# A change to a kernel

A Trainium2 kernel in raw Bass. Each change is traced through the code before it is run; then its result is given, and at the end why.

## The inputs

From the reference program:

~~~python
D_MODEL = 1024
BATCH = 1
SEQ = 1024
DEPTH = 2
CHUNK = 64
N_META = 16
Q_BLOCK = 128
A_HEADS = 4
A_DH = 64
A_DV = 2 * A_DH
A_QK = A_HEADS * 2 * A_DH
A_W = A_HEADS * A_DV
B_HEADS = 8
B_DH = 64
B_W = B_HEADS * B_DH
EVEN_W = A_W + B_W
EVEN_SPLITS = (A_QK, A_QK, A_W, A_W, B_W, B_W, B_W, B_W)
EVEN_IN = 2 * A_QK + 2 * A_W + 4 * B_W
C_HEADS = 8
C_NOPE = 128
C_ROPE = 64
C_DV = 128
C_QK = C_NOPE + C_ROPE
Q_LORA = 512
KV_LORA = 256
C_W = C_HEADS * C_DV
ODD_SPLITS = (Q_LORA, KV_LORA, C_ROPE, C_W)
ODD_IN = Q_LORA + KV_LORA + C_ROPE + C_W
ROPE_THETA = 10000.0
LN_EPS = 1e-5
RMS_EPS = 1e-6
ALPHA = (2.0 * DEPTH) ** 0.25
BETA = (8.0 * DEPTH) ** -0.25
N_EVEN = (DEPTH + 1) // 2
N_ODD = DEPTH // 2
kernel_name = "hybrid_diff_stickbreak_mla_streaming"
_drawn_inputs = setup_inputs
def setup_inputs(seed: int = 0) -> dict:
    key = jax.random.key(seed)
    k = jax.random.split(key, 18)
    n = jax.random.normal
    f32 = jnp.float32
    return {
        "x": n(k[0], (BATCH, SEQ, D_MODEL), f32),
        "meta": n(k[1], (N_META, D_MODEL), f32),
        "ln_g": 1.0 + 0.02 * n(k[2], (DEPTH, D_MODEL), f32),
        "ln_b": 0.02 * n(k[3], (DEPTH, D_MODEL), f32),
        "ev_w_in": n(k[4], (N_EVEN, D_MODEL, EVEN_IN), f32) * D_MODEL ** -0.5,
        "ev_w_out": n(k[5], (N_EVEN, EVEN_W, D_MODEL), f32) * (EVEN_W ** -0.5 * BETA),
        "ev_lam_q1": 0.1 * n(k[6], (N_EVEN, A_DH), f32),
        "ev_lam_k1": 0.1 * n(k[7], (N_EVEN, A_DH), f32),
        "ev_lam_q2": 0.1 * n(k[8], (N_EVEN, A_DH), f32),
        "ev_lam_k2": 0.1 * n(k[9], (N_EVEN, A_DH), f32),
        "ev_subln": 1.0 + 0.02 * n(k[10], (N_EVEN, A_DV), f32),
        "od_w_in": n(k[11], (N_ODD, D_MODEL, ODD_IN), f32) * D_MODEL ** -0.5,
        "od_q_norm": 1.0 + 0.02 * n(k[12], (N_ODD, Q_LORA), f32),
        "od_w_uq": n(k[13], (N_ODD, Q_LORA, C_HEADS * C_QK), f32) * Q_LORA ** -0.5,
        "od_kv_norm": 1.0 + 0.02 * n(k[14], (N_ODD, KV_LORA), f32),
        "od_w_ukv": n(k[15], (N_ODD, KV_LORA, C_HEADS * (C_NOPE + C_DV)), f32) * KV_LORA ** -0.5,
        "od_w_out": n(k[16], (N_ODD, C_W, D_MODEL), f32) * (C_W ** -0.5 * BETA),
    }
def setup_inputs(seed=0):
    import zlib
    import numpy as np
    out = dict(_drawn_inputs(seed))
    spreads = {}
    factors = {'meta': 4.227,
     'ev_lam_q1': 64.0,
     'ev_lam_k1': 6.28,
     'ev_lam_q2': 4.479,
     'ev_lam_k2': 8.0,
     'ev_subln': 8.0,
     'od_q_norm': 8.0,
     'od_w_uq': 2.98,
     'od_kv_norm': 8.0}
    for name, (base, spread) in spreads.items():
        noise = np.random.default_rng([zlib.crc32(name.encode()), seed]).standard_normal(out[name].shape)
        drawn = base * np.exp(spread * noise) if base else spread * noise
        out[name] = jnp.asarray(drawn.astype(out[name].dtype))
    for name, factor in factors.items():
        out[name] = (out[name] * factor).astype(out[name].dtype)
    return out
~~~

## The kernel

This version passes the check below. Parts that the changes do not touch are left out, as marked.

~~~python
import concourse.bass as bass
from concourse import mybir
from collections import namedtuple
from contextlib import ExitStack
import math
import numpy as np
F32 = mybir.dt.float32
F32R = mybir.dt.float32r
BF16 = mybir.dt.bfloat16
F16 = mybir.dt.float16
ALU = mybir.AluOpType
ACT = mybir.ActivationFunctionType
AX_X = mybir.AxisListType.X
META, SEQ, D = 16, 1024, 1024
TOK = META + SEQ
KD = D // 128
# ... lines 17 to 19 left out
NB = SEQ // 128
A_UNITS, B_UNITS, HEADS = 4, 4, 8
UNITS = A_UNITS + B_UNITS
# ... lines 23 to 34 left out
META_Q = NB
# ... lines 36 to 46 left out
def turns_of(blocks):
    if blocks == [META_Q]:
        return [[0]]
    top = blocks[-1] + 1
    return [[0]] + [[a, a + 1] for a in range(1, top, 2)]
# ... lines 52 to 78 left out
GROUPS, TSTEPS = make_groups()
GROUP_STEPS = {g: [t for t in range(len(TSTEPS)) if TSTEPS[t][0] == g] for g in range(len(GROUPS))}
# ... lines 81 to 85 left out
def unit_groups(layer, u):
    return [g for g in range(len(GROUPS)) if GROUPS[g][0] == layer and GROUPS[g][2] == u]
# ... lines 88 to 96 left out
def before_attention(layer):
# ... lines 98 to 105 left out
    for n, (gate, (kind, c, j)) in enumerate(zip(gates, sums)):
        out += [gate, ("LP", kind, c, j)] + [("LS", *s) for s in sums[n + 2:n + 3]]
        if left:
            out.append(left.pop(0))
        if j == LAT_TILES[kind] - 1:
            out.append(("LQ", kind, c))
            left += [("LR", kind, c)] + [("LM", kind, c, k) for k in range(0, LAT_TILES[kind], 2)]
    for gate in gates[len(sums):]:
# ... lines 114 to 116 left out
def in_attention(layer):
    if layer == 0:
        out = proj("q0", 0)[1:]
        for u in range(UNITS):
            k, v, q = (proj(kind, u + 1) if u + 1 < UNITS else [] for kind in ("k0", "v0", "q0"))
# ... lines 122 to 128 left out
BEFORE, WITHIN = [before_attention(n) for n in range(2)], [in_attention(n) for n in range(2)]
PROJ = [s for s in BEFORE[0] + WITHIN[0] + BEFORE[1] + WITHIN[1] if s[0] == "P"]
TILES = [[s[1:3] for s in BEFORE[n] + WITHIN[n] if s[0] == "P" and s[1] != "rms0" and s[3] == 0] for n in range(2)]
O_STEPS = [("O", 0, b) for b in [META_Q] + list(range(NB))] + [("O", 1, b) for b in range(NB)]
O_AT = {s: n for n, s in enumerate(O_STEPS)}
WEIGHTS = TILES[0] + [("y", n) for n in range(NB + 1)] + TILES[1] + [("y", n) for n in range(NB + 1, 2 * NB + 1)]
# ... lines 135 to 141 stand in the diff
RANK = {"pe": "SXTVp", "act": "TSEYQPW", "dve": "PTSMCYFWO", "pool": "CDGQVWO", "sp": "FLO"}
class Lines:
    def __init__(self, banks, table):
        self.table = table
        self.lines, self.ended, self.turns, self.turned = {}, {}, [], {}
# ... lines 147 to 149 left out
    def put(self, engine, line, step, ns, after=(), tail=0, table=None):
        self.lines.setdefault((engine, line), []).append((step, ns, [k for k in after if k], tail, table))
# ... lines 152 to 161 left out
    def run(self):
        while True:
            best = None
            for engine in RANK:
                heads = []
                for rank, line in enumerate(RANK[engine]):
                    steps = self.lines.get((engine, line))
                    at = self.begins(engine, line, steps[0][2]) if steps else None
                    if at is not None:
                        at += self.load(steps[0][4])
                        heads.append((at, rank, line))
                if heads:
                    first = min(heads)[0] + NEAR[engine]
                    at, rank, line = min((h for h in heads if h[0] <= first), key=lambda h: h[1])
# ... lines 176 to 179 left out
            at, engine, line = best
# ... lines 181 to 193 left out
def weave(layer):
    L = Lines(len(TURN_BANKS[layer]), "exp" if layer else None)
# ... lines 196 to 198 left out
    within = WITHIN[layer]
    banks = SCORE_BANKS[layer]
    t0 = s_steps[0][1]
    def last_score(u, c):
        c0, w = CHUNKS[c]
        mine = [s for g in unit_groups(layer, u) for s in score_steps(g) if query_cols(TSTEPS[s[1]][1])[0] < c0 + w]
        return "pe", mine[-1]
# ... lines 206 to 221 left out
        after = [freed(s_steps[n - len(banks)])] if n >= len(banks) else []
# ... lines 223 to 252 left out
    for g in groups:
# ... lines 254 to 273 left out
        if kind == "B":
# ... lines 275 to 278 left out
            if head:
                L.put("pool", "G", y, 700, [("dve", y), evacuated(("P", "g0", u, min(chunk_of(i) for i in blocks))),
                                            evacuated(("P", "g0", u, max(chunk_of(i) for i in blocks)))], 70)
                if u < UNITS - 1:
                    L.put("sp", "F", y, 65, [("pool", y)], 2500)
                    stored.append(y)
# ... lines 285 to 290 left out
        if kind == "A" and g == unit_groups(0, u)[-1]:
# ... lines 292 to 295 left out
        if kind == "C" and g == unit_groups(1, u)[-1] and u + 1 < HEADS:
            L.put("sp", "F", ("L", u + 1), 65, [("dve", y)], 4500)
    n0 = WEIGHT_AT[TILES[layer][-1]] + 1
    first_w = WEIGHT_AT[next(s[1:3] for s in within if s[1] != "rms0" and s[3] == 0)]
    first_split = first_w + 1
    def weight(n):
        kind, u = WEIGHTS[n]
        slot_of = WEIGHTS[n - 2]
        end = ("P", *slot_of, 2) if slot_of[0] != "y" else O_STEPS[slot_of[1]]
        done = [("pe", end)] if end in within or end in FILLS[layer] else []
        stored = []
        if kind == "y":
            stored = [("sp", ("Y", unit_groups(layer, UNITS - 2)[-1]))]
        if n >= first_w + 2:
            L.put("sp", "L", ("LW", n), 65, ([("pool", ("V" if slot_of[0] == "y" else "W", n - 2))] if n - 2 >= first_split else []) + stored, 6500 if kind == "y" and layer else 4500)
        kt = KT_OF.get(kind, KD)
        L.put("pool", "W", ("W", n), 430 * kt, ([("sp", ("LW", n))] if n >= first_w + 2 else []) + done, 70)
        if kind == "y":
            last = ("Y", group_of(layer, O_STEPS[u][2]))
            L.put("pool", "V", ("V", n), 700, [("pool", ("W", n)), ("dve" if layer else "pool", last)], 70)
    for n in range(first_split, n0 + (4 if layer else 2)):
# ... lines 317 to 326 stand in the diff
            L.put("pool", "O", wo, 2400, [("act", wo)], 70)
    if layer == 0:
        for k in range(3):
            v = ("VT", 0, 0, k)
            L.put("pe", "V", v, 330, [], 170)
            L.put_turned(v, ("act", "T", v, 430, [("pe", v)], 100), ("dve", "T", v, 480, [("act", v)], 90))
    first_o = O_STEPS[layer * (NB + 1)]
    turn = {s: n for n, s in enumerate(within)}
    for s in within:
        _, kind, u, c = s
        c0, w = CHUNKS[c]
        before = [read(within[turn[s] - 2])] if turn[s] >= 2 else []
# ... lines 339 to 342 left out
        else:
            if c == 0:
                ready = [("pool", ("W", WEIGHT_AT[kind, u]))] if WEIGHT_AT[kind, u] >= first_split else []
            if kind in ("k0", "kn") and u >= 2:
                end = [last_score(u - 2, 2)]
            if kind in ("q0", "qn", "qr") and u >= 1:
                end = [last_score(u - 1, c)]
# ... lines 350 to 357 left out
        if kind not in NO_HI:
            wait = []
            if kind == "g0" and c == 0 and u >= 1:
                wait = [("dve", ("P", "rms0", u - 1, 2)) if u - 1 < A_UNITS else ("pool", ("Y", unit_groups(0, u - 1)[-1]))]
            if kind == "qr":
                older = [r for r in within[:turn[s]] if r[1] == "qr"]
# ... lines 364 to 378 left out
        if kind in ("v0", "vn") and c == 2:
            old = unit_groups(layer, u - 2)[-1] if u >= 2 else None
            gone = ("pe", ("X", old, len(turns_of(GROUPS[old][4])) - 1)) if old is not None else None
            ready = ("dve", s)
            if layer == 0 and u >= A_UNITS:
                free = ("dve", ("F", u - 2)) if u < A_UNITS + 2 else None
                L.put("pool", "D", ("D", u), 2900, [ready, free, ("pe", ("VT", 0, u - 1, 2))], 70)
                ready = ("pool", ("D", u))
            for k in range(3):
                v = ("VT", layer, u, k)
                L.put("pe", "V", v, 330, [ready], 170)
                L.put_turned(v, ("act", "T", v, 430, [("pe", v), gone], 100), ("dve", "T", v, 480, [("act", v)], 90))
    o_ready = [("pool", ("V", WEIGHT_AT["y", O_AT[first_o]])), evacuated(within[-1])]
    o_ready += [(WO_OWNER[k], ("WO", layer, k)) for k in range(KD)]
    for n, o in enumerate(FILLS[layer]):
        if n:
            o_ready = [("pool", ("V", WEIGHT_AT["y", O_AT[o]])), *[freed(x) for x in s_steps[-3:]]]
        if n > 1:
            o_ready.append(("dve", ("OA", *FILLS[layer][n - 2][1:])))
        for j in range(6 * KD):
            L.put("pe", "p", o if j == 6 * KD - 1 else (*o, j), 232, o_ready, 170)
        if layer:
            L.put("sp", "O", o, 200, [last_score(HEADS - 2, 2), ("pool", ("V", n0))], 5000)
            L.put("dve", "O", ("OA", *o[1:]), 2700, [("pe", o), ("sp", o)], 90)
    return L
def make_orders():
    order = {e: [] for e in RANK}
    def every(step, *engines):
        for e in engines or order:
            order[e].append(step)
    def projected(s):
        if s[0] == "P" and s[1] != "rms0" and s[3] == 0:
            n = WEIGHT_AT[s[1:3]]
            every(("LW", n + 2), "sp")
            every(("W", n + 1), "pool")
        every(s)
    for layer in range(2):
# ... lines 416 to 418 left out
        else:
            for s in O_STEPS[:NB + 1]:
                every(("OA", *s[1:]), "dve")
                every(s, *[e for e in order if e != "pe" or s not in FILLS[0]])
# ... lines 423 to 455 left out
S_CHUNK = {}
# ... lines 457 to 477 left out
T_TURN, RING, _t, _r = {}, {}, 0, 0
# ... lines 479 to 485 left out
        RING[_s[1], _s[2]] = _r
# ... lines 487 to 499 left out
B_GROUPS = [g for g in range(len(GROUPS)) if GROUPS[g][1] == "B"]
GATED = {g: n + 1 for n, g in enumerate(g for g in B_GROUPS if GROUPS[g][3] == 1)}
# ... lines 502 to 513 left out
def trunk_kernel(nc, ht, x, meta, w0, wo0, w1, wuq_n, wuq_r, wukv, wo1, lng, lnb, lam, subln,
                 qnorm, kvnorm, dist, masks, eyeb, rope, out):
    yd = nc.dram_tensor("y_scratch", (2, UNITS, 128, TOK), F32, kind="Internal").ap()
    gd = nc.dram_tensor("gate_scratch", (HEADS, 128, TOK), F32, kind="Internal").ap()
    hd = nc.dram_tensor("h1_scratch", (SEQ, D), F32, kind="Internal").ap()
    ctx = ExitStack()
    with ctx:
        def sem(name):
            return ctx.enter_context(nc.semaphore(name))
        def sb(name, shape, dt, where=ctx):
            return where.enter_context(nc.sbuf_tensor(name, shape, dt))
        with ExitStack() as st:
            big = sb("big", [128, 2, KD, TOK], F32R, st)
        woraw = sb("woraw", [128, 2, KD, TOK], F32)
        wraw = sb("wraw", [128, 2, KD * 128], F32)
        wsp = sb("wsp", [128, 2, 2, KD, 128], F32R)
# ... lines 530 to 533 left out
        stat = sb("stat", [128, 4, 16], F32)
        small = sb("small", [128, 64], F32)
        lamv = sb("lamv", [128, 4, DH], F32)
        eps = sb("eps", [128, 2], F32)
        rmsg = sb("rmsg", [128, 8], F32)
# ... lines 539 to 548 stand in the diff
        distt = sb("distt", [128, TOK], F16, st)
# ... lines 550 to 559 stand in the diff
        st2 = ExitStack()
        xres = sb("xres", [128, 2, D], F32, st2)
        res = sb("res", [128, 2, D], F32, st2)
        lngb = sb("lngb", [128, 2, D], F32, st2)
        st2.close()
        st2 = ExitStack()
        lraw = sb("lraw", [128, QL_T + KVL_T, TOK], F32, st2)
        gtmp = sb("gtmp", [128, 2, TOK], F32, st2)
        st2.close()
        st.close()
        st = ExitStack()
        kh = sb("kh", [128, 2, 2, TOK], F32R, st)
        qh = sb("qh", [128, 2, TOK], F32R, st)
        qpe = sb("qpe", [128, 2, 2, TOK], F32R, st)
        vtok1 = sb("vtok1", [128, 2, 2, 9, 128], F32R, st)
        vt1 = sb("vt1", [128, TOK], F32, st)
        gate1 = sb("gate1", [128, TOK], F32, st)
        ot1 = sb("ot1", [128, TOK], F32, st)
        ring1 = sb("ring1", [128, NRING, 2, 512], F32R, st)
        pb1 = sb("pb1", [128, 2, 2, TOK], F32, st)
        ropet = sb("ropet", [128, 2, TOK], F32, st)
        kpe = sb("kpe", [128, TOK], F32R, st)
        rtmp = sb("rtmp", [128, 2, 352], F32, st)
        lsq = rtmp
        st.close()
        st = ExitStack()
        xres1 = sb("xres1", [128, 2, D], F32, st)
        sb("pad_to_qpe", [128, 6 * TOK - 2 * D], F32, st)
        res1 = sb("res1", [128, 2, D], F32, st)
        sb("pad_to_ropet", [128, 4 * TOK - 2 * D + 4 * 9 * 128 + 3 * TOK + NRING * 1024 + 4 * TOK], F32, st)
        lngb1 = sb("lngb1", [128, 2, D], F32, st)
        st.close()
# ... lines 592 to 594 left out
        L0T = dict(ring=ring, pb=pb, vtok=vtok, vt=vt, gate=gate, ot=ot)
        L1T = dict(ring=ring1, pb=pb1, vtok=vtok1, vt=vt1, gate=gate1, ot=ot1)
        def bufs(layer):
            return L1T if layer else L0T
        names = """consts const_pool x_in_0 x_in_1 x_in_2 x_in_3 x_in_4 x_in_5 x_hi x_split
            w_raw_0 w_raw_1 w_ready y_split wo_hi wo_split_pool wo_split_dve
            wo_in_0 wo_in_1 wo_in_2 wo_in_3 wo_in_4 wo_in_5 wo_in_6 wo_in_7 proj_done proj_hi proj_evac proj_read rms_log rms_inverse q_copied lat_sq lat_sum lat_root lat_norm lat_split
            s_done s_free_dve s_free_act max_ready exp_done inverted v_cleared v_stepped y_gated p_ready_dve p_ready_pool
            tr_done tr_hi tr_lo pv_done o_tmp o_evac sq_done unit_done y_stored_0 y_stored_1
            g_stored_0 g_stored_1 g_loaded lam_exp rope_in lnp_in res_in_0 res_in_1
# ... lines 605 to 610 stand in the diff
            return bank[2 * ((n - (NB + 1) * (n > NB)) % 2) + half]
        def slot(name, n):
            return S[f"{name}_{n % 2}"]
        def arrived(eng, name, n):
            eng.wait_ge(slot(name, n), 16 * (n // 2 + 1))
        def all_arrived(eng, name, count):
            for n in range(max(count - 2, 0), count):
                arrived(eng, name, n)
        block = ctx.enter_context(nc.Block())
        lo_hi = lambda ap: ap.bitcast(F32)
# ... lines 621 to 642 left out
        LAST0 = last_turn("g0", UNITS - 1)
        LAST1 = last_turn("qn", HEADS - 1)
        def last_store(layer):
            return STORE_AT["Y", unit_groups(layer, UNITS - 2)[-1]]
        def group_cols(g):
            blocks = GROUPS[g][4]
            return (0, META) if blocks == [META_Q] else (META + 128 * blocks[0], 256)
        @block.sync
        def _(sp):
            def weights(upto):
                while issued[0] <= min(upto, len(WEIGHTS) - 1):
# ... lines 654 to 657 left out
                    if kind == "y":
                        _, layer, b = O_STEPS[u]
# ... lines 660 to 662 left out
                        dst = wraw[:, n % 2, 0:(KD - 1) * 128].rearrange("p (k c) -> p k c", k=KD - 1)
                        src = yd[layer, 0:KD - 1, :, c0:c0 + 128].rearrange("u p c -> p u c")
                    else:
                        dst, src = wraw[:, n % 2, 0:KT_OF[kind] * 128], w_src(kind, u)
# ... lines 667 to 679 stand in the diff
                sp.dma_start(xin[:, k0:k0 + KD // 2, c0:c0 + w], ht[:, k0:k0 + KD // 2, c0:c0 + w])\
                    .then_inc(S[f"x_in_{n}"], 16)
            sp.dma_start(eyebf[:, :], eyeb).then_inc(S["consts"], 16)
            sp.dma_start(mask[:, :, :], masks).then_inc(S["consts"], 16)
# ... lines 684 to 689 left out
            for s in ORDER["sp"]:
                if s[0] == "LW":
                    weights(s[1])
                if s[0] == "WL":
                    out_weight(*s[1:])
                if s[0] == "P":
                    if s == ("P", "cq", 0, 0):
                        sp.wait_ge(S["tr_lo"], T_TURN[("O", 0, NB - 1), 1] + 1)
                        all_arrived(sp, "h_stored", NB)
# ... lines 699 to 702 left out
                if s in STORE_AT:
                    if s[0] == "F":
                        u = s[1]
                        sp.wait_ge(S["unit_done"], u + 1)
                        dst, src = yd[0, u], ot[:, :]
                    else:
                        layer, kind, u, head, _ = GROUPS[s[1]]
                        c0, w = group_cols(s[1])
                        if kind == "B":
                            sp.wait_ge(S["y_gated"], GATED[s[1]])
# ... lines 713 to 716 left out
                if s[0] == "L":
                    if s[1] == 0:
                        all_arrived(sp, "g_stored", HEADS)
                    else:
                        sp.wait_ge(S["o_evac"], unit_groups(1, s[1] - 1)[-1] + 1)
                    sp.dma_start(gate1[:, :], gd[s[1]]).then_inc(S["g_loaded"], 16)
                if s[0] == "O" and O_AT[s] in (0, NB + 1):
# ... lines 724 to 726 left out
                    else:
                        sp.wait_ge(S["o_evac"], unit_groups(0, UNITS - 1)[-1] + 1)
                    g_, b_ = (lngb1 if layer else lngb)[:, 0, :], (lngb1 if layer else lngb)[:, 1, :]
                    sp.dma_start(g_, lng[layer:layer + 1, :].to_broadcast([128, D])).then_inc(S["lnp_in"], 16)
                    sp.dma_start(b_, lnb[layer:layer + 1, :].to_broadcast([128, D])).then_inc(S["lnp_in"], 16)
                if s[0] == "O":
# ... lines 733 to 740 left out
                    elif layer:
                        sp.wait_ge(S["s_done"], S_CHUNK[GROUP_STEPS[unit_groups(1, HEADS - 2)[-1]][-1], 0, 2] + 1)
# ... lines 743 to 749 left out
        def _(pool):
# ... lines 751 to 765 left out
            def split_weights(upto):
                while split_[0] <= min(upto, len(WEIGHTS) - 1):
# ... lines 768 to 770 left out
                    kt, i = KT_OF.get(kind, KD - 1), STATIONARY.index((kind, u))
                    if i >= 2:
# ... lines 773 to 775 left out
                        else:
                            pool.wait_ge(S["proj_done"], last_turn(*before) + 1)
# ... lines 778 to 786 left out
            def split_last(n):
                _, layer, b = O_STEPS[n]
# ... lines 789 to 792 left out
                else:
                    pool.wait_ge(S["y_gated"], GATED[g])
                w = META if b == META_Q else 128
                split(wsp[:, slot_, 0, KD - 1, 0:w], wsp[:, slot_, 1, KD - 1, 0:w], bufs(layer)["ot"][:, c0:c0 + w])\
                    .then_inc(S["w_ready"], 1)
# ... lines 798 to 804 stand in the diff
                if layer == 0:
                    pool.wait_ge(S["x_split"], len(X_PIECES))
                else:
                    pool.wait_ge(S["proj_done"], last_turn("g1", HEADS - 1) + 1)
                    arrived(pool, "g_stored", HEADS - 2)
                    arrived(pool, "g_stored", HEADS - 1)
                for part in range(2):
                    ins = nc.gpsimd.tensor_scalar(bufs(layer)["vtok"][:, :, part, 0, :],
# ... lines 813 to 817 left out
            def copy_queries(s):
# ... lines 819 to 829 left out
                if gated[0]:
                    pool.wait_ge(S["y_gated"], gated[0])
                q = qst if kind == "q0" else qpe
                for m in range(2):
                    a, b = (0, 64) if kind == "q0" or m == 0 else (64, 0)
                    ins = nc.gpsimd.tensor_scalar(q[b:b + 64, m, :, cc], lo_hi(q[a:a + 64, m, :, cc]), 1.0, 1.0,
# ... lines 836 to 840 left out
            def step_values(u):
# ... lines 842 to 845 left out
                if u > A_UNITS + 1:
                    pool.wait_ge(S["o_evac"], unit_groups(0, u - 2)[-1] + 1)
# ... lines 848 to 857 left out
            def gate_group(g):
# ... lines 859 to 863 left out
                nc.gpsimd.tensor_tensor(ot[:, c0:c0 + w], ot[:, c0:c0 + w], gate[:, c0:c0 + w], ALU.mult)\
                    .then_inc(S["y_gated"], 1)
# ... lines 866 to 934 left out
        def _(act):
            A = nc.scalar.activation
            def split_x():
                for n, (k0, c0, w) in enumerate(X_PIECES):
                    act.wait_ge(S[f"x_in_{n}"], 16)
                    ks = slice(k0, k0 + KD // 2)
                    A(big[:, 0, ks, c0:c0 + w], xin[:, ks, c0:c0 + w], ACT.Copy).then_inc(S["x_hi"], 1)
# ... lines 942 to 955 left out
            def evacuate(s):
# ... lines 957 to 963 left out
                act.wait_ge(S["proj_done"], turn + 1)
# ... lines 965 to 970 left out
                elif kind == "g0":
                    if c == 0 and u >= 1:
                        if u - 1 < A_UNITS:
                            act.wait_ge(S["proj_evac"], last_turn("rms0", u - 1) + 1)
                        else:
                            act.wait_ge(S["y_gated"], GATED[unit_groups(0, u - 1)[-1]])
# ... lines 977 to 984 left out
                elif kind in ("kpe", "qr"):
# ... lines 986 to 990 left out
                    for z in range(4):
                        a = 32 * (z ^ 1)
                        ins = A(rtmp[32 * z:32 * z + 32, 0, 0:w], src[a:a + 32, 0:w], ACT.Copy)
                elif kind == "kn":
                    ins = A(kh[:, u % 2, 0, cc], src[:, 0:w], ACT.Copy)
                elif kind == "qn":
                    ins = A(qh[:, 0, cc], src[:, 0:w], ACT.Copy)
                ins.then_inc(S["proj_hi"], 1)
            def mean_log(s):
                _, _, u, c = s
                c0, w = CHUNKS[c]
                act.wait_ge(S["proj_done"], PTURN[s] + 1)
                A(sq[:, c0:c0 + w], bank[TURN_BANK[s]][:, 0:w], ACT.Ln, bias=eps[:, 0:1], scale=1.0 / 128)\
                    .then_inc(S["rms_log"], 1)
            def inverse_root(u):
                act.wait_ge(S["rms_log"], len(CHUNKS) * (u + 1))
# ... lines 1007 to 1013 stand in the diff
                    g = unit_groups(layer, u - 2)[-1]
                    act.wait_ge(S["pv_done"], RING[g, len(turns_of(GROUPS[g][4])) - 1] + 1)
                if k == 0 and u == 0:
                    act.wait_ge(S["v_cleared"], layer + 1)
                act.wait_ge(S["tr_done"], T_TURN[s] + 1)
                for dst, _, src in v_parts(s, 0):
                    ins = A(dst, src, ACT.Copy)
                ins.then_inc(S["tr_hi"], 1)
            def sigmoids(t, c):
                g, i, slot = TSTEPS[t]
                if GROUPS[g][1] != "B":
                    return
                rows = META if i == META_Q else 128
# ... lines 1027 to 1029 left out
                b = S_CHUNK[t, 0, c]
                act.wait_ge(S["s_done"], b + 1)
                src = bank[S_BANK[b]][0:rows, 0:w]
                A(tb[0:rows, t // 2 % 2, t % 2, c0:c0 + w], src, ACT.Sigmoid, scale=-SCALE64).then_inc(S["s_free_act"], 1)
            def exps(t, m):
                g, i, slot = TSTEPS[t]
                layer, kind, u, head, _ = GROUPS[g]
# ... lines 1037 to 1039 left out
                rows = META if i == META_Q else 128
# ... lines 1041 to 1054 left out
            def turned_weights(g, k):
# ... lines 1056 to 1058 left out
                if r >= NRING:
                    act.wait_ge(S["pv_done"], r - NRING + 1)
                act.wait_ge(S["tr_done"], t + 1)
                A(R[0:rows, r % NRING, 0, 0:w], bank[T_BANK[t]][0:rows, 0:w], ACT.Copy).then_inc(S["tr_hi"], 1)
            def output(g):
# ... lines 1064 to 1067 left out
                act.wait_ge(S["pv_done"], RING[g, len(turns_of(blocks)) - 1] + 1)
                act.wait_ge(S["o_evac"], g)
                A(otmp[:, 0:w], PO[64:128, 0:w], ACT.Copy).then_inc(S["o_tmp"], 1)
# ... lines 1071 to 1078 left out
            def store_block(s):
# ... lines 1080 to 1085 left out
                act.dma_start(dst[128 * b:128 * b + 128, :], (res1 if layer else res)[:, n % 2, :])\
                    .then_inc(slot("h_stored", NB * layer + b), 16)
            def turned_h(s):
                b = s[2]
                c0, w = query_cols(b)
                for k in range(2):
                    t = T_TURN[s, k]
                    act.wait_ge(S["tr_done"], t + 1)
                    A(h1t[:, 0, 4 * k:4 * k + 4, c0:c0 + w],
                      bank[T_BANK[t]][:, :].rearrange("p (j c) -> p j c", j=4)[:, :, 0:w], ACT.Copy).then_inc(S["tr_hi"], 1)
# ... lines 1096 to 1100 left out
            for s in ORDER["act"]:
# ... lines 1102 to 1123 left out
                elif s[0] == "SQ":
                    act.wait_ge(S["o_evac"], unit_groups(0, s[1])[-1] + 1)
# ... lines 1126 to 1129 left out
                    A(sq[:, :], ot[:, :], ACT.Square).then_inc(S["sq_done"], 1)
# ... lines 1131 to 1143 left out
        def _(dve):
# ... lines 1145 to 1162 left out
            def split_x():
                for n, (k0, c0, w) in enumerate(X_PIECES):
                    dve.wait_ge(S["x_hi"], n + 1)
                    ks = slice(k0, k0 + KD // 2)
                    V.tensor_tensor(big[:, 1, ks, c0:c0 + w], xin[:, ks, c0:c0 + w], lo_hi(big[:, 0, ks, c0:c0 + w]),
                                    ALU.subtract).then_inc(S["x_split"], 1)
# ... lines 1169 to 1174 left out
            def evacuate(s):
# ... lines 1176 to 1180 left out
                if kind in NO_HI + ("rms0",):
                    dve.wait_ge(S["proj_done"], turn + 1)
# ... lines 1183 to 1249 left out
            def scores(t, m, c):
# ... lines 1251 to 1261 left out
                dve.wait_ge(S["s_done"], b + 1)
# ... lines 1263 to 1273 left out
            def maxima(t, m):
# ... lines 1275 to 1281 left out
                if kind == "A":
                    dve.wait_ge(S["s_free_dve"], S_FREED[S_CHUNK[t, m, n - 1]])
# ... lines 1284 to 1293 left out
            def weights(t):
# ... lines 1295 to 1310 left out
                elif kind == "B":
                    dve.wait_ge(S["s_free_act"], S_FREED[S_CHUNK[t, 0, len(chunks) - 1]])
# ... lines 1313 to 1315 left out
                else:
                    dve.wait_ge(S["s_free_act"], S_FREED[S_CHUNK[t, 0, len(chunks) - 1]])
# ... lines 1318 to 1322 left out
            def turned_weights(g, k):
# ... lines 1324 to 1327 left out
                V.tensor_tensor(R[0:rows, r % NRING, 1, 0:w], bank[T_BANK[t]][0:rows, 0:w],
                                lo_hi(R[0:rows, r % NRING, 0, 0:w]), ALU.subtract).then_inc(S["tr_lo"], 1)
            def output(g):
                layer, kind, u, head, blocks = GROUPS[g]
                B = bufs(layer)
                c0, w = group_cols(g)
                O = B["ot"]
                if kind == "A":
                    if u >= 1 and g == unit_groups(0, u)[0]:
                        arrived(dve, "y_stored", STORE_AT["F", u - 1])
                    dve.wait_ge(S["pv_done"], RING[g, len(turns_of(blocks)) - 1] + 1)
                    V.tensor_copy(O[:, c0:c0 + w], PO[:, 0:w]).then_inc(S["o_evac"], 1)
# ... lines 1340 to 1342 left out
                if kind == "B":
                    n = STORE_AT["Y", g - 9 - head] + 2 if u == UNITS - 1 else STORE_AT["Y", g + 1 - head]
                    arrived(dve, "y_stored", n - 2)
                    if g == unit_groups(0, A_UNITS)[0]:
# ... lines 1347 to 1349 left out
                    for i in blocks:
                        q0, rows_ = query_cols(i)
                        at = slice(q0 - c0, q0 - c0 + (META if i == META_Q else 128))
                        last = 0 if i == META_Q else i + 1
                        ins = V.scalar_tensor_tensor(out=O[rows, c0 + at.start:c0 + at.stop], in0=PO[0:64, at],
                                                     scalar=vlast[:, u % 2, head, last:last + 1], in1=otmp[:, at],
                                                     op0=ALU.add, op1=ALU.add)
                    ins.then_inc(S["o_evac"], 1)
                else:
                    dve.wait_ge(S["g_loaded"], 16 * (u + 1))
                    dve.wait_ge(S["pv_done"], RING[g, len(turns_of(blocks)) - 1] + 1)
# ... lines 1361 to 1367 stand in the diff
                dve.wait_ge(S["proj_evac"], last_turn("rms0", u) + 1)
                dve.wait_ge(S["rms_inverse"], u + 1)
                V.tensor_tensor(ot[:, :], ot[:, :], sq[:, :], ALU.mult).then_inc(S["unit_done"], 1)
            def add_block(s):
                _, layer, b = s
                n = O_AT[s]
                rows = META if b == META_Q else 128
# ... lines 1375 to 1378 left out
                if n - (NB + 1) * layer >= 2:
                    before = O_STEPS[n - 2]
                    if before[2] != META_Q:
                        arrived(dve, "h_stored", NB * layer + before[2])
# ... lines 1383 to 1394 left out
            def norm_block(s):
                _, layer, b = s
                n = O_AT[s]
                rows = META if b == META_Q else 128
# ... lines 1399 to 1410 left out
            def turned_h(s):
                b = s[2]
                c0, w = query_cols(b)
                for k in range(2):
                    t = T_TURN[s, k]
                    dve.wait_ge(S["tr_hi"], t + 1)
                    V.tensor_tensor(h1t[:, 1, 4 * k:4 * k + 4, c0:c0 + w],
                                    bank[T_BANK[t]][:, :].rearrange("p (j c) -> p j c", j=4)[:, :, 0:w],
                                    lo_hi(h1t[:, 0, 4 * k:4 * k + 4, c0:c0 + w]), ALU.subtract).then_inc(S["tr_lo"], 1)
# ... lines 1420 to 1457 left out
        def _(pe):
# ... lines 1459 to 1468 left out
            def project(s):
# ... lines 1470 to 1476 left out
                if kind == "cq" and u == 0:
                    pe.wait_ge(S["tr_lo"], T_TURN[("O", 0, (c0 + w - 1 - META) // 128), 1] + 1)
                bank_free(s)
                if (kind, u, c) == ("cq", 0, 0):
                    pe.wait_ge(S["y_evac"], NB - 1)
# ... lines 1482 to 1484 left out
                for k in range(kt):
                    if turn < len(CHUNKS) and k % (KD // 2) == 0:
                        pe.wait_ge(S["x_split"], 2 * turn + k // (KD // 2) + 1)
                    for a, b in ((0, 0), (0, 1), (1, 0)):
# ... lines 1489 to 1491 left out
                        if last:
                            ins.then_inc(S["proj_done"], 1)
                        else:
                            yield
            def norm_sum(s):
# ... lines 1497 to 1500 left out
                mm(bank[TURN_BANK[s]][:, 0:w], ones[:, :], sq[:, c0:c0 + w], start=True, stop=True)\
                    .then_inc(S["proj_done"], 1)
# ... lines 1503 to 1527 left out
            def scores(t, m, c):
# ... lines 1529 to 1556 left out
                ins.then_inc(S["s_done"], 1)
            def turn_weights(g, k):
# ... lines 1559 to 1566 left out
                at = 0
# ... lines 1568 to 1577 left out
            def product(g, k):
                layer, kind, u, head, blocks = GROUPS[g]
                B = bufs(layer)
                turns = turns_of(blocks)
                w_all = META if blocks == [META_Q] else 256
                t, r = T_TURN[g, k], RING[g, k]
# ... lines 1584 to 1586 left out
                if k == 0 and g == unit_groups(layer, u)[0]:
                    pe.wait_ge(S["tr_lo"], T_TURN["VT", layer, u, 2] + 1)
                for part in (0, 1):
                    if part == 1:
                        pe.wait_ge(S["tr_lo"], t + 1)
                    at = 0
                    for tile in turns[k]:
                        wide = w_all if (tile == 0 or tile <= blocks[0] + 1) else 128
                        o0 = w_all - wide
                        rows = META if blocks == [META_Q] else 128
                        v = B["vtok"]
# ... lines 1598 to 1601 left out
                        for j, l in enumerate(prods):
                            ins = mm(PO[:, o0:o0 + wide], l, B["ring"][0:rows, r % NRING, part, at:at + wide],
                                     start=(k == 0 and tile == turns[0][0] and part == 0 and j == 0),
                                     stop=(k == len(turns) - 1 and tile == turns[k][-1] and part == 1))
                        at += wide
                ins.then_inc(S["pv_done"], 1)
            def out_block(s):
                _, layer, b = s[:3]
                n = O_AT[s[:3]]
                pe.wait_ge(S["w_ready"], WEIGHT_AT["y", n] + 1)
                if n in (0, NB + 1):
                    for owner in ("pool", "dve"):
                        pe.wait_ge(S["wo_split_" + owner], WO_OWNER.count(owner) * (layer + 1))
                if n > (NB + 1) * layer + 1:
                    pe.wait_ge(S["y_evac"], n - 1)
                elif n in (0, NB + 1):
                    pe.wait_ge(S["proj_evac"], (LAST1 if layer else LAST0) + 1)
                else:
                    for b_ in (-1, -2, -3):
                        x_ = len(S_OWNER) + b_ if layer else S_CHUNK[FIRST_C, 0, 0] + b_
                        pe.wait_ge(S["s_free_" + S_OWNER[x_]], S_FREED[x_])
                for half in range(2):
                    dst = out_bank(n, half)
                    for k in range(KD):
                        for a, c in ((0, 0), (0, 1), (1, 0)):
                            last = half == 1 and k == KD - 1 and a == 1
                            ins = mm(dst[:, :], wsp[:, SLOT["y", n], a, k, :], wok[:, c, k, 512 * half:512 * half + 512],
                                     start=(k == 0 and a == 0 and c == 0), stop=(k == KD - 1 and a == 1))
                            if last:
                                ins.then_inc(S["y_done"], 1)
                            else:
                                yield
            def turn_h(s):
                _, layer, b = s
                n = O_AT[s]
                rows = META if b == META_Q else 128
                pe.wait_ge(S["h_ready"], n + 1)
                for k in range(2):
                    t = T_TURN[s, k]
                    pe.wait_ge(S["tr_lo"], T_BEFORE[t] + 1)
                    for j in range(4):
                        ins = nc.tensor.transpose(bank[T_BANK[t]][:, 128 * j:128 * j + rows],
                                                  res[0:rows, n % 2, 128 * (4 * k + j):128 * (4 * k + j) + 128],
                                                  eye[0:rows, 0:rows])
                    ins.then_inc(S["tr_done"], 1)
            waiting = []
            ahead = None
            for s in ORDER["pe"]:
# ... lines 1650 to 1668 left out
                elif s[0] == "X":
                    product(*s[1:])
                elif s[0] == "O":
# ... lines 1672 to 1679 left out
                    if s[1] == 0:
                        if waiting:
                            turn_h(waiting.pop())
                        waiting.append(s)
                elif s[0] == "OT":
                    turn_h(waiting.pop())
def kernel(**inputs):
# ... lines 1687 to 1713 left out
    wo0 = a["ev_w_out"][0].reshape(KD, 128, D).transpose(1, 0, 2)
    wo1 = a["od_w_out"][0].reshape(KD, 128, D).transpose(1, 0, 2)
# ... lines 1716 to 1726 left out
    arrays = dict(ht=ht, x=a["x"][0], meta=a["meta"], w0=w0, w1=w1, wuq_n=wuq_n, wuq_r=wuq_r, wukv=wukv,
                  wo0=wo0, wo1=wo1, lng=a["ln_g"], lnb=a["ln_b"], lam=lam, subln=a["ev_subln"].reshape(128, 1),
# ... lines 1729 to 1741 left out
~~~

## The check

Each version is built for the chip and then run in the instruction-level simulator with its race detector on. The run must end, and the outputs must be finite and agree with the reference within bounds. A version can fail by a data race, a semaphore race, a deadlock, NaN or inf, wrong values, a read of memory that it has not written, or a refusal by the build. The simulator fills memory that was never written with NaN and refuses most reads of bytes that still belong to an earlier tile.

## Change 1, to the kernel above

~~~diff
--- before.py
+++ after.py
@@ -135,7 +135,8 @@
 WEIGHT_AT = {s: n for n, s in enumerate(WEIGHTS)}
 STATIONARY = WEIGHTS
 WO_ORDER = [list(range(KD)), [6, 7, 4, 5, 0, 1, 2, 3]]
-FILLS = [O_STEPS[:1], O_STEPS[NB + 1:NB + 1 + 2]]
+EARLY_WO = 4
+FILLS = [O_STEPS[:2], O_STEPS[NB + 1:NB + 1 + 2]]
 WO_OWNER = ["dve" if k % 3 == 1 else "pool" for k in range(KD)]
 TABLE_NS = 1283
 NEAR = {"pe": 0, "act": 0, "dve": 0, "pool": 0, "sp": 0}
@@ -317,10 +318,14 @@
         weight(n)
     for at, k in enumerate(WO_ORDER[layer]):
         gone = ("pe", within[-1]) if layer == 0 or k < QL_T else ("pe", ("P", "vn", HEADS - 1, 2)) if k < QL_T + KVL_T else None
+        pre_x = unit_groups(0, UNITS - 2)[-1]
+        pre_x = ("pe", ("X", pre_x, len(turns_of(GROUPS[pre_x][4])) - 1))
+        if layer == 0 and k < EARLY_WO:
+            gone = last_score(UNITS - 2, 2) if k < 2 else pre_x
         y_in = ("sp", ("LW", n0 + 1)) if layer and k < QL_T else None
-        L.put("sp", "O", ("WL", layer, k), 65, [gone, y_in], 4000 + (1900 * at if layer == 0 else 2200 * max(at - 3, 0)))
+        L.put("sp", "O", ("WL", layer, k), 65, [gone, y_in], 4000 + (1900 * max(at - 3, 0) if layer == 0 else 2200 * max(at - 3, 0)))
         wo = ("WO", layer, k)
-        L.put("act", "W", wo, 950, [("sp", ("WL", layer, k))], 100)
+        L.put("act", "W", wo, 950, [("sp", ("WL", layer, k)), ("pe", within[-1]) if layer == 0 else None], 100)
         if WO_OWNER[k] == "dve":
             L.put("dve", "W", wo, 1250, [("act", wo)], 90)
         else:
@@ -539,10 +544,11 @@
         wok = big[:, :, :, 0:D]
         st = ExitStack()
         kst = sb("kst", [128, 2, 2, TOK], F32R, st)
+        ot = sb("ot", [128, TOK], F32, st)
+        vtok = sb("vtok", [128, 2, 2, 9, 128], F32R, st)
         qst = sb("qst", [128, 2, 2, TOK], F32R, st)
         vt = sb("vt", [128, TOK], F32, st)
         gate = sb("gate", [128, TOK], F32, st)
-        ot = sb("ot", [128, TOK], F32, st)
         sq = sb("sq", [128, TOK], F32, st)
         otmp = sb("otmp", [64, 256], F32, st)
         vlast = sb("vlast", [64, 2, 2, NB + 1], F32, st)
@@ -550,10 +556,14 @@
         st2 = ExitStack()
         xin = sb("xin", [128, KD, TOK], F32, st2)
         st2.close()
-        vtok = sb("vtok", [128, 2, 2, 9, 128], F32R, st)
         ring = sb("ring", [128, NRING, 2, 512], F32R, st)
         tb = sb("tb", [128, 2, 2, TOK], F32, st)
         pb = sb("pb", [128, 2, 2, TOK], F32, st)
+        st.close()
+        st = ExitStack()
+        pre = [sb("pre_keys", [128, 2, D], F32, st)]
+        sb("pad_to_values", [128, 5 * TOK - 2 * D], F32, st)
+        pre.append(sb("pre_values", [128, 2, D], F32, st))
         st.close()
         st = ExitStack()
         h1t = sb("h1t", [128, 2, KD, TOK], F32R, st)
@@ -605,6 +615,8 @@
             y_done y_evac ln_stats ln_root h_ready h_stored_0 h_stored_1
             act_step dve_step pool_step""".split()
         S = {n: sem(n) for n in names}
+        def raw_out(layer, k):
+            return pre[k // 2][:, k % 2, :] if layer == 0 and k < EARLY_WO else woraw[:, 1, k, 0:D]
         def out_bank(n, half):
             if n == NB:
                 return bank[(4, 7)[half]]
@@ -667,13 +679,18 @@
                     sp.dma_start(dst, src).then_inc(slot("w_raw", n), 16)
                     issued[0] += 1
             def out_weight(layer, k):
+                if layer == 0 and k == 0:
+                    sp.wait_ge(S["s_done"], S_CHUNK[GROUP_STEPS[unit_groups(0, UNITS - 2)[-1]][-1], 0, 2] + 1)
+                if layer == 0 and k == 2:
+                    g = unit_groups(0, UNITS - 2)[-1]
+                    sp.wait_ge(S["pv_done"], RING[g, len(turns_of(GROUPS[g][4])) - 1] + 1)
                 if layer and k == QL_T + KVL_T:
                     sp.wait_ge(S["y_done"], NB + 1)
                 if layer and k == QL_T:
                     sp.wait_ge(S["proj_done"], last_turn("vn", HEADS - 1) + 1)
-                if k == 0:
+                if k == (0 if layer else EARLY_WO):
                     sp.wait_ge(S["proj_done"], (LAST1 if layer else LAST0) + 1)
-                sp.dma_start(woraw[:, 1, k, 0:D], (wo1 if layer else wo0)[:, k, :]).then_inc(S[f"wo_in_{k}"], 16)
+                sp.dma_start(raw_out(layer, k), (wo1 if layer else wo0)[:, k, :]).then_inc(S[f"wo_in_{k}"], 16)
             issued = [0]
             weights(0)
             for n, (k0, c0, w) in enumerate(X_PIECES):
@@ -798,7 +815,7 @@
                 ready_[0] += 1
             def out_weight(layer, k):
                 pool.wait_ge(S["wo_hi"], KD * layer + WO_ORDER[layer].index(k) + 1)
-                nc.gpsimd.tensor_tensor(wok[:, 1, k, :], woraw[:, 1, k, 0:D], lo_hi(wok[:, 0, k, :]), ALU.subtract)\
+                nc.gpsimd.tensor_tensor(wok[:, 1, k, :], raw_out(layer, k), lo_hi(wok[:, 0, k, :]), ALU.subtract)\
                     .then_inc(S["wo_split_pool"], 1)
                 split_out[0] += 1
             def clear_meta_values(layer):
@@ -1007,7 +1024,9 @@
                 A(sq[:, :], sq[:, :], ACT.Exp, scale=-0.5).then_inc(S["rms_inverse"], 1)
             def out_weight(layer, k):
                 act.wait_ge(S[f"wo_in_{k}"], 16 * (layer + 1))
-                A(wok[:, 0, k, :], woraw[:, 1, k, 0:D], ACT.Copy).then_inc(S["wo_hi"], 1)
+                if layer == 0 and k == 0:
+                    act.wait_ge(S["proj_done"], LAST0 + 1)
+                A(wok[:, 0, k, :], raw_out(layer, k), ACT.Copy).then_inc(S["wo_hi"], 1)
             def turned_v(s):
                 _, layer, u, k = s
                 if k == 0 and u >= 2:
@@ -1361,7 +1380,7 @@
                     V.tensor_tensor(O[:, c0:c0 + w], PO[:, 0:w], gate1[:, c0:c0 + w], ALU.mult).then_inc(S["o_evac"], 1)
             def out_weight(layer, k):
                 dve.wait_ge(S["wo_hi"], KD * layer + WO_ORDER[layer].index(k) + 1)
-                V.tensor_tensor(wok[:, 1, k, :], woraw[:, 1, k, 0:D], lo_hi(wok[:, 0, k, :]), ALU.subtract)\
+                V.tensor_tensor(wok[:, 1, k, :], raw_out(layer, k), lo_hi(wok[:, 0, k, :]), ALU.subtract)\
                     .then_inc(S["wo_split_dve"], 1)
             def gated(s):
                 u = s[1]
~~~

### Trace

1. The diff, hunk by hunk.
   - Constants: `EARLY_WO = 4`, and `FILLS[0]` grows from one output block to two (meta and block 0).
   - `weave`: `WL` steps 0 to 3 of layer 0 depend on unit 6's last score or last product. The act step `WO` gains a dependence on the last projection.
   - Layout: `ot` and `vtok` move up behind `kst`. New `pre_keys` and `pre_values` are laid over the start of the region.
   - `raw_out` picks the raw tile.
   - SP `out_weight` gets two waits and moves the `LAST0` wait to k = 4.
   - Pool, act and DVE read `raw_out`. Act waits on `proj_done` at k = 0.

2. Layout in fp32 words, with TOK = 1040.
   - New order: `kst` 0-4160, `ot` 4160-5200, `vtok` 5200-9808, `qst` 9808-13968, `vt` to 15008, `gate` to 16048, `sq` to 17088, `otmp` to 17344, `vlast` to 17380, `distt` (fp16, 520 words) 17384-17904, then `ring`, `tb`, `pb`.
   - Before, `vtok` stood at 13296-17904, so `ring` starts at 17904 in both.
   - `xin` (8320 words) now begins at 17904, and `tb` plus `pb` alone hold 8320, so it ends within `pb`. The region does not grow.

3. Do the new tiles lie on dead bytes?
   - `pre_keys` covers 0-2048. If `kst` is indexed by `u % 2` first, as `kh[:, u % 2, 0, cc]` is, that is slot 0 (2080 words). The `kst` accesses themselves are left out.
   - `pre_values` begins at 2048 + 5200 - 2048 = 5200, the start of `vtok`. It covers 2048 of slot 0's 2304 words.
   - Unit 6 uses slot 0 and unit 7 uses slot 1. No unit 8 writes slot 0 in layer 0.

4. Waits before the four early loads.
   - k = 0: SP waits on `s_done` for unit 6's last step, chunk 2. Unit 6 is of kind B, so m = 0 is the only map. `s_done` sits on the matmul, and matmuls complete in order, so all reads of slot 0's keys are finished.
   - k = 2: SP waits on `pv_done` of unit 6's last turn, which covers every read of slot 0's values.
   - k = 1 and k = 3 follow those waits on the same queue.
   - k = 4 to 7 still write `woraw[:, 1, k]`, which aliases `big`, and k = 4 waits for `LAST0 + 1`.

5. Can the hi part overwrite `big` while projections read it? The loads no longer imply that wait for k = 0. Act has `if layer == 0 and k == 0: act.wait_ge(S["proj_done"], LAST0 + 1)`, and `WO_ORDER[0]` starts with 0. Pool and DVE write `wok[:, 1, k]` only after `wo_hi`. That is ordered. The operands are SBUF fp32, legal on all three engines, and every `wo_in_k` still counts 16 per layer.

6. `xin` now overlaps more of `tb` and `pb`. PE's first three projections wait for `x_split` up to 2·2 + 1 + 1 = 6 before any score is issued. A writer of `tb`, `pb` or `ring` that follows `s_done` or `tr_done` is therefore behind all six splits. The printed act writers do so. `vtok` no longer overlaps `xin`, and its clear waits on `x_split` anyway.

7. `h1t` (0-16640) against `ot`.
   - Before, `ot` began at 10400 = 8320 + 2·1040, which is `h1t[:, 1, 2]`. Now it begins at 4160 = 4·1040, which is `h1t[:, 0, 4]`.
   - Column for column, block b of `h1t` still falls on block b of `ot`. PE has waited for that block's `w_ready`, so `split_last` has read it.
   - `pre_keys` and `pre_values` under `h1t` are consumed before `wo_split_*` lets the first output block run.

8. `h1t` against `gate`, which was `h1t[:, 1, 1]` and is now misaligned.
   - `h1t[:, 1, 7, c]` is word 15600 + c, so `gate` column 592 + c. The meta block writes `gate` columns 592-607, which belong to group [4, 5] of unit 7 (528-783). Pool reads them in `gate_group`.
   - From block 0's transpose on, PE has waited for the `w_ready` of y2. Layer 0's weave stops at `n0 + 2`, so that pool step comes after every `G`.
   - For meta, PE has waited for y1's `w_ready` and for `wo_split_pool`. Whether one of these follows `G` [4, 5] in pool order lies in left-out lines. The printed lines do not show a race, but the margin is thin.

9. `xres` starts at 16640 and now meets `sq`, `otmp`, `vlast` and `distt`. The printed layer-0 wait at the first `O` is for `o_evac` of the last group. `otmp` and `vlast` are read by the instruction that gives it.

10. The second fill: banks and weights. `out_bank(1, half)` is `bank[2]` and `bank[3]`. `out_block` for n = 1 waits for the last three scores of layer 0 to be freed, and the weave adds the same three `freed` keys. `V` for y1 exists, since the range ends at `n0 + 2`. Non-PE engines keep both blocks after the weave through `s not in FILLS[0]`.

11. Does the PE loop cope with two fills? At an `O` of layer 0 it runs `if waiting: turn_h(waiting.pop())`. At block 0's end it pops meta and waits for `h_ready >= 1`. DVE reaches that step only after the attention. If the second fill's last piece were placed before the last `X`, PE would wait on DVE while DVE waits on act's `o_tmp`, and act on `pv_done`: a deadlock. The fill is 48 pieces of 232 ns, about 11 us, at the lowest rank, and can start only once the last scores are freed. The remaining transposes and products outrank it. Its place depends on left-out costs, and lines 1672 to 1679 may matter too.

12. Weighing. The riskiest new access is the early DMA over unit 6's keys and values, closed by `sp.wait_ge(S["pv_done"], ...)` and the `s_done` wait before it. No fault is certain on the printed lines. The possible failures are the early `turn_h` (deadlock) first and the misaligned `gate` (race) second. The careful offsets and paired waits favour a pass, so the forecast is that this version passes.

Verdict before the run: it passes the check (chance of passing: 62 in 100).

### Result

The version failed with a data race.

~~~text
RaceCondition: Single-core race (core 0)
WRITE(h1t) without proper synchronization with prior op READ(gate) which is Pool instruction #172, but this WRITE is only synchronized with Pool instructions through #171.
Prior Instruction I-957 :  PL TensorTensor wait:S[o_evac]>=58 out=[dt.float32@ot_set+528:[[1040, 128], [1, 256]]] in=[dt.float32@ot_set+528:[[1040, 128], [1, 256]], dt.float32@gate_set+528:[[1040, 128], [1, 256]]] op=AluOpType.mult  update:S[y_gated]++1
Current Instruction I-6036 : DVE TensorTensor wait:S[tr_hi]>=206 out=[dt.float32r@h1t_set+12480:[[16640, 128], [1040, 4], [1, 16]]] in=[dt.float32@bank6_set:[[512, 128], [128, 4], [1, 16]], dt.float32@h1t_set+4160:[[16640, 128], [1040, 4], [1, 16]]] op=AluOpType.subtract  update:S[tr_lo]++1
~~~

## Trying a fix

Step 8 found this place and left it open. The message's DVE write starts at `h1t` word 12480; its fourth run, 15600 to 15615, is `gate` columns 592 to 607. Pool #172, `gate_group` for columns 528 to 783, reads them. DVE needs a `y_gated` wait before that write.

~~~diff
--- before.py
+++ after.py
@@ -1434,4 +1434,6 @@
                     t = T_TURN[s, k]
                     dve.wait_ge(S["tr_hi"], t + 1)
+                    if b == META_Q and k == 1:
+                        dve.wait_ge(S["y_gated"], GATED[unit_groups(0, UNITS - 1)[-1]])
                     V.tensor_tensor(h1t[:, 1, 4 * k:4 * k + 4, c0:c0 + w],
                                     bank[T_BANK[t]][:, :].rearrange("p (j c) -> p j c", j=4)[:, :, 0:w],
~~~

The wait puts all of unit 7's gate reads, and so Pool #172, before the first DVE write that reaches `gate`; later blocks follow in DVE order. Pool's last gating needs only `o_evac`, which DVE gives before this step, so a deadlock is unlikely. No layer 1 group increments `y_gated`. The remaining risk is another race of the moved tiles, hidden until now, at later blocks. Chance of passing: 84 in 100.

The patched version passed the check.

The run confirms the missing wait and shows no deadlock or second fault in the simulator; the patched version was not run on a chip. The patch cures the race and keeps both fills and the early loads. It gives up an overlap of meta's write with the last gating. The reported pair needs only the gating of group [4, 5]; the patch also waits for that of [6, 7], whose `gate` columns are first met by block 1's write (columns 736 to 863). "needs only `o_evac`" guesses at left-out `gate_group` lines: the `G` entry also lists two `evacuated(("P", "g0", ...))` keys.

## Why change 1 failed

When two engines touch the same bytes and one of them writes, the later access must be ordered after the earlier one, by a wait or by a chain of waits and queue order; the Trainium skill's architecture page calls unsynchronised access a real hazard. A chip could gate with overwritten values; how often the timing would allow it is not run. In the passing kernel `gate` began at word 9360, exactly `h1t[:, 1, 1]`, so meta's write met only meta's `gate` columns, already protected by `split_last`'s `y_gated` wait before `w_ready`.

The trace in hindsight. Step 8 found the pair that raced, then let it go with "The printed lines do not show a race". It left the order to `wo_split_pool` or y1's `w_ready`, either of which would help only if it happened to follow that Pool read. The printed `WO` entries depend on `("pe", within[-1])` and their loads, not on any gating, and `w_ready` for y1 needs only its own block's group. So no printed wait ahead of meta's write named the gating that mattered.

Step 7 checked column alignment for `ot` and found it kept. Step 8 found it lost for `gate`, which should have outweighed the rest.

Step 12 ranked step 11's deadlock above this race and then forecast a pass on "careful offsets and paired waits". The patched version keeps two blocks in `FILLS[0]` and does not hang in the simulator, so the deadlock that step 11 allowed for did not occur. Step 12 also called the early DMA the riskiest new access, but the message names neither of its tiles. The deciding offsets, of `gate` in step 2 and of `ot` in step 7, hold.

To carry over. When a layout change shifts a buffer under a later overlay, recompute which columns each block's write now hits. Require that every earlier access to those columns is ordered before the write, by a wait or by a chain of waits and queue order that can be followed in the code, because the old column-for-column match may have been the protection.
